# A change to a kernel

A Trainium2 kernel in Tile. Each change is traced through the code before it is run; then its result is given, and at the end why.

## The inputs

From the reference program:

~~~python
D_MODEL = 1024
BATCH = 1
SEQ = 2048
DEPTH = 1
DEC_BATCH = 1
DEC_SEQ = 512
PAST_LEN = 128
GRID_W = 64
D_MIX = D_MODEL
N_MIXERS = 4
GROUP_W = D_MIX // N_MIXERS
HEAD_DIM = 64
GROUP_HEADS = GROUP_W // HEAD_DIM
EPS = 1e-6
SGU_CHUNK = 128
DN_HEADS = GROUP_HEADS
DN_DK = HEAD_DIM
DN_DV = HEAD_DIM
DN_CHUNK = 64
CONV_K = 5
DN_CONV_CH = DN_HEADS * (2 * DN_DK + DN_DV)
ATT_HEADS = GROUP_HEADS
ATT_KV_HEADS = 2
ATT_QBLOCK = 128
ROPE_THETA = 10000.0
ROPE_AXIS_DIM = HEAD_DIM // 2
ROPE_FREQS = ROPE_AXIS_DIM // 2
POOL_WINDOWS = (2, 4, 8, 16)
POOL_GROUP = GROUP_W // len(POOL_WINDOWS)
IN_WIDTHS = (
    GROUP_W, GROUP_W, GROUP_W,
    DN_HEADS * DN_DK, DN_HEADS * DN_DK, DN_HEADS * DN_DV,
    DN_HEADS * DN_DV, 2 * DN_HEADS, 2 * DN_HEADS,
    ATT_HEADS * HEAD_DIM, ATT_KV_HEADS * HEAD_DIM,
    ATT_KV_HEADS * HEAD_DIM, ATT_HEADS * HEAD_DIM,
    GROUP_W, GROUP_W,
)
IN_COLS = sum(IN_WIDTHS)
kernel_name = "hybrid_parallel_group_encoder"
~~~

## The kernel

This version passes the check below. Parts that the changes do not touch are left out, as marked.

~~~python
from contextlib import ExitStack
import concourse.bass as bass
import concourse.tile as tile
from concourse import mybir
from concourse._compat import with_exitstack
F32 = mybir.dt.float32
F16 = mybir.dt.float16
I32 = mybir.dt.int32
AF = mybir.ActivationFunctionType
ALU = mybir.AluOpType
AX = mybir.AxisListType
PSUM = bass.MemoryType.PSUM
DRAM = bass.MemoryType.DRAM
WS = 256.0
IWS = 1.0 / WS
MS = 1.0 / 16.0
EPS = 1e-6
KSC = 16.0
SSC = 8.0
DSC = 16.0
KNOW = False
EARLY = 4
RP = 500000
NAA = 3
MAGIC = float(0x5F3759DF)
class Trunk:
    BANKS = dict(A=("a0", "a1"), B=("b0", "b1"), C=("c",), D=("d0", "d1"), E=("e",),
                 S=("a0", "a1", "b1"), O=("b0",), M=("c", "d1", "d0"), X=("e",), P=("a0", "a1", "e"),
                 AA=("a0", "a1", "d0"), NA=("a0", "a1"), B0=("b0", "b1", "c", "e"), S0=("a0", "a1"), M0=("c", "b1"), X0=("e",),
                 M2=("c", "d1"), X1=("e", "d0"), X2=("e", "d0", "a0", "a1", "b1", "c"), S2=("a0", "a1", "b1"))
    def __init__(self, tc, NP, NS, ins, outs):
        self.tc, self.nc = tc, tc.nc
        self.I, self.O = ins, outs
        self.turn, self.pools = {}, []
        self.NP, self.NS = NP, NS
        self.T = NP + NS
        self.NB, self.NT = self.T // 512, self.T // 128
        self.seqs = [(0, NP), (NP, NS)]
        self.first = {s // 512 for s, n in self.seqs}
        self.last = {(s + n) // 512 - 1 for s, n in self.seqs}
    def rsqrt_pool(self, pool, y, x, shape, tag):
        G, V = self.nc.gpsimd, self.nc.vector
        t = pool.tile(shape, F32, tag=tag + "_t", name=tag + "_t", bufs=2)
        V.tensor_scalar(y.bitcast(I32), x.bitcast(I32), -0.5, MAGIC, op0=ALU.mult, op1=ALU.add)
        for _ in range(3):
            G.tensor_tensor(t, y, y, op=ALU.mult)
            G.tensor_tensor(t, t, x, op=ALU.mult)
            G.tensor_scalar(t, t, -0.5, 1.5, op0=ALU.mult, op1=ALU.add)
            G.tensor_tensor(y, t, y, op=ALU.mult)
    def rsqrt(self, pool, y, x, shape, tag):
        V = self.nc.vector
        t = pool.tile(shape, F32, tag=tag + "_t", name=tag + "_t", bufs=2)
        V.tensor_scalar(y.bitcast(I32), x.bitcast(I32), -0.5, MAGIC, op0=ALU.mult, op1=ALU.add)
        for _ in range(3):
            V.tensor_tensor(t, y, y, op=ALU.mult)
            V.scalar_tensor_tensor(t, t, -0.5, x, op0=ALU.mult, op1=ALU.mult)
            V.scalar_tensor_tensor(y, t, 1.5, y, op0=ALU.add, op1=ALU.mult)
    def pool(self, ctx, name, bufs=1, side="left"):
        p = ctx.enter_context(self.tc.tile_pool(name=name, bufs=bufs, side=side, reuse_waits="tile"))
        self.pools.append((name, p))
        return p
    def split3(self, parts, x, V=None):
        V = V or self.nc.vector
        for i, p in enumerate(parts):
            V.tensor_copy(p, x)
            if i < 2:
                V.tensor_tensor(x, x, p, op=ALU.subtract)
    def bank(self, tag, shape, name):
        g = self.BANKS[tag]
        self.turn[tag] = self.turn.get(tag, -1) + 1
        return self.ps.tile(shape, F32, tag=g[self.turn[tag] % len(g)], name=name, bufs=1)
    def split_w(self, pool, src, cols, tag, stage=None):
        nc = self.nc
        t = pool.tile([128, 2, 8, cols], F16, tag=tag, name=tag)
        for c in range(0, cols, 128):
            n = min(128, cols - c)
            w = self.stage() if stage is None else stage
            nc.sync.dma_start(w[:, :, :n], src[:, c:c + n].rearrange("(k p) c -> p k c", p=128))
            self.split_w_sb(t[:, :, :, c:c + n], w[:, :, :n])
        return t
    def stage(self):
        return self.st.tile([128, 8, 128], F32, tag="wst", name="wst")
    def split_w_sb(self, t, w):
        nc = self.nc
        nc.scalar.activation(t[:, 0], w, AF.Copy, scale=WS)
        nc.vector.scalar_tensor_tensor(t[:, 1], w, WS, t[:, 0], op0=ALU.mult, op1=ALU.subtract)
    def mm_fm(self, ps, w, x):
        pe = self.nc.tensor
        n = 0
        for k in range(8):
            for a, b in ((0, 0), (1, 0), (0, 1)):
                xk = x[k][:, b, :] if isinstance(x, list) else x[:, b, k, :]
                pe.matmul(ps, w[:, a, k, :], xk, start=n == 0, stop=n == 23)
                n += 1
    def mm_fm2(self, ps, w, x, mid=None):
        for k in range(8):
            for p, v in zip(ps, w):
                for i, (a, b) in enumerate(((0, 0), (1, 0), (0, 1))):
                    self.nc.tensor.matmul(p, v[:, a, k, :], x[k][:, b, :], start=k + i == 0, stop=k == 7 and i == 2)
            if mid and k == 3:
                mid()
    def consts(self, ctx):
        tc, nc, I = self.tc, self.nc, self.I
        self.cp = cp = self.pool(ctx, "const")
        self.nw = cp.tile([128, 8], F32, name="nw")
        self.ident = cp.tile([128, 128], F32, name="ident")
        self.ps = ctx.enter_context(tc.tile_pool(name="psum", bufs=1, space=PSUM))
        self.dram = ctx.enter_context(tc.tile_pool(name="dram", bufs=1, space=DRAM))
        NB, NT = self.NB, self.NT
        d = self.dram
        self.XS = [d.tile([128, 2, 8, 512], F16, name=f"xs{b}") for b in range(NB)]
        self.KX = [d.tile([4, 3, 64, 4, 2, 128], F16, name=f"kx{b}") for b in range(NB)]
        self.KV = [d.tile([4, 128, 512], F32, name=f"kv{b}") for b in range(NB)]
        self.MIX = [[d.tile([128, 2, 512], F16, name=f"mix{b}_{f}") for f in range(8)] for b in range(NB)]
        self.DG = [d.tile([128, 1024], F32, name=f"dg{b}") for b in range(NB)]
        self.XL = [d.tile([128, 1024], F32, name=f"xl{b}") for b in range(NB)]
        self.OD = [d.tile([128, 4, 256], F32, name=f"od{b}") for b in range(NB)]
        self.AT = [[d.tile([128, 2, 512], F16, name=f"at{t}_{i}") for i in range(2)] for t in range(NT)]
        self.SZ = [[d.tile([128, 512], F32, name=f"sz{b}_{f}") for f in range(4)] for b in range(NB)]
        self.QS = [d.tile([2, 4, 64, 512], F16, name=f"qs{b}") for b in range(NB)]
        self.KS = [d.tile([2, 2, 64, 512], F16, name=f"ks{b}") for b in range(NB)]
        self.TT = [[d.tile([128, 2, 512], F16, name=f"tt{t}_{i}") for i in range(2)] for t in range(NT)]
        self.DIF = [[d.tile([128, 512], F32, name=f"dif{b}_{f}") for f in range(2)] for b in range(NB)]
        self.MXD = [[d.tile([128, 512], F32, name=f"mxd{b}_{f}") for f in range(2)] for b in range(NB)]
        self.VT = [d.tile([128, 4, 260], F16, name=f"vt{b}") for b in range(NB)]
        self.LCJ = cp.tile([128, NT, 8], F32, name="lcj")
        self.C16 = cp.tile([128, NT, 3, 8], F16, name="c16")
        self.EG = [cp.tile([128, NT, 4], F32, name=f"eg{i}") for i in range(2)]
        self.NEG = [cp.tile([128, NT, 4], F32, name=f"neg{i}") for i in range(2)]
        self.KDS = [cp.tile([128, NT, 4], F32, name=f"kds{i}") for i in range(2)]
        self.EGT = cp.tile([128, NT, 8], F32, name="egt")
        self.RQK = cp.tile([128, NT, 8], F32, name="rqk")
    def load(self, name, shape, src=None, pool=None):
        t = (pool or self.cp).tile(shape, F32, tag=name, name=name)
        self.nc.sync.dma_start(t, self.I[name] if src is None else src)
        return t
    def late_consts(self, p):
        nc, I, cp = self.nc, self.I, self.cp
        load = lambda name, shape: self.load(name, shape, None, p)
        self.convw = load("convw", [128, 6, 5])
        self.ones2 = load("ones2", [128, 2])
# ... lines 142 to 144 left out
        for i, n in enumerate(("negf", "negb")):
            t = cp.tile([128, 128], F16, tag=n + "h", name=n)
            nc.gpsimd.dma_start(t, I[n])
            self.neg.append(t)
        self.id16 = cp.tile([128, 128], F16, name="id16")
        nc.vector.tensor_copy(self.id16, self.ident)
        self.dnw = cp.tile([128, 1], F32, name="dnw")
# ... lines 152 to 154 left out
        self.sel = cp.tile([24, 8], F16, name="sel")
        nc.gpsimd.dma_start(self.sel, I["sel"])
    def phase1(self):
        tc, nc, I = self.tc, self.nc, self.I
        V, A, G, PE = nc.vector, nc.scalar, nc.gpsimd, nc.tensor
        NB = self.NB
        with ExitStack() as ctx:
            P = lambda n, b: self.pool(ctx, n, b, "right")
            xp, ho, sp, rp = P("x1", 5), P("h1o", 1), P("s1", 2), P("raw", 2)
            wp, he, ep, gp = P("w1", 1), P("h1e", 1), P("e1", 2), P("gt", 1)
            W, C = {}, {}
            def get_w(c, stage=None):
                if c not in W:
                    if c == "tm":
                        W[c] = self.split_w(wp, I["wtm"], 400, "wtm")
                    else:
                        W[c] = self.split_w(wp, I["wg1"][:, c * 128:(c + 1) * 128], 128, f"w1_{c}", stage)
                return W[c]
            def sgu_consts():
                C["w"] = sgu = gp.tile([128, 4, 128], F32, name="sgu")
                nc.sync.dma_start(sgu, I["sguT"])
                C["b"] = sgb = gp.tile([128, 2, 128], F32, name="sgb")
                for h in range(4):
                    nc.sync.dma_start(sgb[(h % 2) * 64:(h % 2) * 64 + 64, h // 2, :],
                                      I["sgu_b"][h:h + 1, :].to_broadcast([64, 128]))
            raws, sums = {}, {}
            def row_sums(b):
                ss = sums[b] = sp.tile([128, 4], F32, tag="ssx", name="ssx")
                for tt in range(4):
                    t0 = b * 512 + tt * 128
                    xm = sp.tile([128, 1024], F32, tag="xm", name="xm")
                    nc.sync.dma_start(xm, I["x"][t0:t0 + 128, :])
                    A.activation(xm, xm, AF.Square, accum_out=ss[:, tt:tt + 1])
            def load_x(b):
                xt = []
                def load_xt(k):
                    if b == 0 and k > 4:
                        xk = ep.tile([128, 512], F32, tag="cv", name="xt") if k < 7 else \
                            ep.tile([128, 512], F32, tag="sq", name="xt", bufs=1)
                    else:
                        xk = xp.tile([128, 512], F32, tag="xt", name="xt")
                    nc.sync.dma_start(xk, I["xT"][k * 128:(k + 1) * 128, b * 512:(b + 1) * 512])
                    xt.append(xk)
                if b == 0:
                    r0 = rp.tile([128, 6, 516], F32, tag="raw", name="sq0")
                    x0 = rp.tile([128, 6, 516], F32, tag="raw", name="sq1")
                    sp_ = self.bank("D", [128, 4], "ss0")
                    for k in range(8):
# ... lines 203 to 210 left out
                        for tt in range(4):
                            PE.matmul(sp_[:, tt:tt + 1], sq[:, tt * 128:(tt + 1) * 128], self.ones[:, 0:1],
                                      start=k == 1 and tt == 0, stop=k == 7, skip_group_check=True)
                    nc.sync.dma_start(self.nw, I["norm_w"].rearrange("(k p) -> p k", p=128))
                    nc.sync.dma_start(self.ident, I["ident"])
                    get_w(0)
                    row_sums(1)
                    ss = sp.tile([128, 4], F32, tag="ss0", name="ss0")
                    V.tensor_scalar(ss, sp_, 1.0 / 1024.0, EPS, op0=ALU.mult, op1=ALU.add)
                else:
                    if b > 1:
                        row_sums(b)
                    for k in range(8):
                        load_xt(k)
                    ss = sums.pop(b)
                    V.tensor_scalar(ss, ss, 1.0 / 1024.0, EPS, op0=ALU.mult, op1=ALU.add)
                r = sp.tile([128, 4], F32, tag="rx", name="rx")
# ... lines 228 to 232 left out
                xs = (ho if b % 2 else he).tile([128, 2, 8, 512], F16, tag="xs", name="xs")
                for k in range(8):
# ... lines 235 to 237 left out
                    if k == 3:
                        C["stt"], C["act"] = stt.ins, act.ins
                    (V if b == 0 and k % 2 else G).tensor_tensor(xs[:, 1, k, :], xt[k], xs[:, 0, k, :], op=ALU.subtract)
                nc.sync.dma_start(self.XS[b], xs)
                return xs
            def conv(b):
# ... lines 244 to 246 left out
                for ct in range(6):
                    cv = ep.tile([128, 512], F32, tag="cv", name="cv")
# ... lines 249 to 252 left out
                    if ct < 4:
                        s, pair = 1 - ct // 2, ct % 2
                        dst = cv if s else ep.tile([128, 512], F32, tag=f"k{pair}", name="k", bufs=1)
                        A.activation(dst, cv, AF.Silu)
                        if not s:
                            keys.append(dst)
                        hl = ep.tile([128, 2, 512], F16, tag="hl", name="hl")
                        A.activation(hl[:, 0], dst, AF.Copy, scale=KSC)
                        V.scalar_tensor_tensor(hl[:, 1], dst, KSC, hl[:, 0], op0=ALU.mult, op1=ALU.subtract)
                        for par in range(2):
                            rows = slice(par * 64, par * 64 + 64)
                            for p in range(3):
                                nc.sync.dma_start(self.KX[b][:, p, :, par * 2 + pair, s, :].rearrange("t d f -> d t f"),
                                                  hl[rows, p % 2].rearrange("d (t f) -> d t f", t=4))
                        if not s:
                            continue
                        sq = ep.tile([128, 512], F32, tag="sq", name="sq", bufs=1)
# ... lines 270 to 273 left out
                    else:
                        v = ep.tile([128, 512], F32, tag=f"v{ct}", name="v", bufs=1)
                        C["silu"] = A.activation(v, cv, AF.Silu).ins
                        vs.append(v)
                x8 = ep.tile([128, 4, 8], F32, tag="x8", name="x8")
                V.tensor_scalar(x8[:, :, 4:8], sq_ps, EPS, None, op0=ALU.add)
                kv = ep.tile([128, 4, 2, 4, 64], F32, tag="kv", name="kv", bufs=1)
                heads = lambda x: x.rearrange("p (a b) d -> p a b d", a=2)
                turned = lambda x: x.rearrange("p b a d -> p a b d")
                def turn(t2, parts):
                    tp = self.bank("B", [128, 2, 2, 2, 64], "tp")
                    for i in range(2):
                        for pr in range(2):
                            tt = 2 * t2 + i
                            PE.transpose(tp[:, i, pr].rearrange("p a d -> p (a d)"),
                                         parts[pr][:, tt * 128:(tt + 1) * 128], self.ident)
                    return tp
                for t2 in range(2):
                    tp = turn(t2, keys)
                    sq = ep.tile([128, 2, 4, 64], F32, tag="sq", name="sqk", bufs=1)
# ... lines 294 to 302 left out
                vsc = ep.tile([128, 4, 4], F32, tag="vsc", name="vsc")
# ... lines 304 to 312 left out
            def qkv(b, xs):
                raw = rp.tile([128, 6, 516], F32, tag="raw", name="raw")
# ... lines 315 to 328 left out
            def tmajor(b, xs):
                w = get_w("tm")
                av = ep.tile([128, 4, 256], F32, tag="av", name="av", bufs=1)
                vt = ep.tile([128, 4, 2, 130], F16, tag="vt", name="vt", bufs=1)
# ... lines 333 to 350 left out
                sq = sp.tile([128, 16, 64], F32, tag="xm", name="sqa")
                A.activation(sq.rearrange("p a d -> p (a d)"), av.rearrange("p a d -> p (a d)"), AF.Square)
                s4 = sp.tile([128, 16], F32, tag="s4", name="s4")
                V.tensor_reduce(s4, sq, axis=AX.X, op=ALU.add)
                V.tensor_scalar(s4, s4, 1.0 / 64.0, EPS, op0=ALU.mult, op1=ALU.add)
                r4 = ep.tile([128, 16], F32, tag="r4", name="r4")
# ... lines 357 to 360 left out
            def sgu_mix(b, av):
                for ft in range(2):
                    mx = self.bank("D", [128, 4, 128], "mx")
                    for tt in range(4):
                        for hh in range(2):
                            h = 2 * ft + hh
                            PE.matmul(mx[hh * 64:(hh + 1) * 64, tt, :], av[:, tt, h * 64:(h + 1) * 64],
                                      C["w"][:, h, :], start=True, stop=True)
                    t1 = ep.tile([128, 4, 128], F32, tag="sq", name="t1", bufs=1)
                    V.tensor_tensor(t1, mx, C["b"][:, ft:ft + 1, :].to_broadcast([128, 4, 128]), op=ALU.add)
                    nc.sync.dma_start(self.MXD[b][ft], t1.rearrange("p t i -> p (t i)"))
            self.BA = gp.tile([128, self.NT, 16], F32, name="ba")
            self.ones = gp.tile([128, 128], F32, name="ones")
# ... lines 374 to 376 left out
            early = ho.tile([128, 2, 8, 512], F16, tag="xs", name="early").bitcast(F32).rearrange(
# ... lines 378 to 398 left out
    def gates(self, p):
        tc, nc, I = self.tc, self.nc, self.I
        V, A, G, PE = nc.vector, nc.scalar, nc.gpsimd, nc.tensor
# ... lines 402 to 404 left out
        T = lambda name, shape: p.tile(shape, F32, tag=name, name=name)
# ... lines 406 to 413 left out
        V.tensor_scalar(b, b, 1.0, None, op0=ALU.add)
# ... lines 415 to 417 left out
        V.tensor_tensor(xa, al, bc(dt), op=ALU.add)
        V.scalar_tensor_tensor(e, xa, -1.0, xa, op0=ALU.mult, op1=ALU.min)
        A.activation(e, e, AF.Exp)
        V.tensor_scalar(u, e, 1.0, None, op0=ALU.add)
        A.activation(l, u, AF.Ln)
        V.scalar_tensor_tensor(u, u, -1.0, e, op0=ALU.add, op1=ALU.subtract)
        V.tensor_tensor(l, l, u, op=ALU.subtract)
        V.scalar_tensor_tensor(l, xa, 0.0, l, op0=ALU.max, op1=ALU.add)
# ... lines 426 to 429 left out
        V.tensor_tensor(rk2, rk, rk, op=ALU.mult)
# ... lines 431 to 455 left out
    SRC = ("bz0", "bz1", "QA", "QB", "C", "D", "cz0", "cz1", "dz0", "dz1", "au0", "au1", "az0", "az1")
    def fold(self):
        nc, I, G, PE, A = self.nc, self.I, self.nc.gpsimd, self.nc.tensor, self.nc.scalar
        self.late = []
        self.W2, self.folded, self.nw2 = {}, {}, 0
        bd = self.wp.tile([128, 2, 128], F32, name="bd")
        G.memset(bd, 0.0)
        for g in range(4):
            r = slice((g % 2) * 64, (g % 2) * 64 + 64)
            nc.sync.dma_start(bd[r, g // 2, r], I["pool_w"][g])
        self.bd = bd
    def weights(self, *names):
        nc, I, PE, A = self.nc, self.I, self.nc.tensor, self.nc.scalar
# ... lines 469 to 475 left out
        for n in names:
            self.W2[n] = self.wp.tile([128, 2, 8, 128], F16, tag=f"w2_{self.nw2 % 5}", name="w2")
# ... lines 478 to 494 left out
    def phase2(self, names, ep, shared, after=None):
        tc, nc, I = self.tc, self.nc, self.I
        V, A, G, PE = nc.vector, nc.scalar, nc.gpsimd, nc.tensor
        NB, W = self.NB, self.W2
        second = "QA" not in names
        tags = "A" if shared else "X"
        if not second:
            wp = self.wp
            qw = wp.tile([128, 4], F32, name="qw")
# ... lines 504 to 506 left out
            pedge = wp.tile([128, 2, 2, 8], F32, name="pedge")
            nc.sync.dma_start(pedge, I["pedge"])
            pinv = wp.tile([128, 2], F32, name="pinv")
            nc.sync.dma_start(pinv, I["pinv"])
            rexp, blk = [], wp.tile([128, 8], F32, name="blk")
            nc.sync.dma_start(blk, I["blk"])
            for h in (4, 2):
                rexp.append(wp.tile([3 * h, 128], F16, name=f"rexp{h}"))
                nc.gpsimd.dma_start(rexp[-1], I[f"rexp{h}"])
            self.psc = wp.tile([128, 2], F32, name="psc")
            nc.sync.dma_start(self.psc, I["pool_scale"].rearrange("(f p) -> p f", p=128))
        def tmp(name, bufs=4):
            return ep.tile([128, 528], F32, tag="tmp", name=name, bufs=bufs)
        def tmp512(name):
            return tmp(name, 4)[:, 0:512]
        pools = {}
        def gate(n, xs, dst, tags):
            acc = self.bank(tags, [128, 512], "accz")
            self.mm_fm(acc, W[n], xs)
            A.activation(dst, acc, AF.Tanh, scale=0.5 * IWS)
            V.scalar_tensor_tensor(dst, dst, 1.0, acc, op0=ALU.add, op1=ALU.mult)
        def norm_sums(sq, h):
            sb = self.bank("NA", [128, 512], "ssp")
            for tt in range(4):
                PE.matmul(sb[:, tt * h:tt * h + h], sq[:, tt * 128:tt * 128 + 128], blk[:, 0:4] if h == 4 else blk[:, 4:6],
                          start=True, stop=True)
            s = ep.tile([128, 4, h], F32, tag=f"s{h}", name="s")
            V.tensor_scalar(s.rearrange("p t h -> p (t h)"), sb[:, 0:4 * h], 1.0 / 64.0, EPS, op0=ALU.mult, op1=ALU.add)
            r = ep.tile([128, 4, h], F32, tag=f"r{h}", name="r")
            self.rsqrt_pool(ep, r, s, [128, 4, h], f"r{h}")
            r16 = ep.tile([128, 4, 3, h], F16, tag=f"r16{h}", name="r16")
            self.split3([r16[:, :, i, :] for i in range(3)], r, G)
            return r16
        def norm_turn(r16, h):
            sb = self.bank("NA", [128, 512], "turned")
            for tt in range(4):
                PE.matmul(sb[0:3 * h, tt * 128:tt * 128 + 128], r16[:, tt].rearrange("p i h -> p (i h)"), self.id16,
                          start=True, stop=True)
            rt = ep.tile([12, 512], F16, tag="rt16", name="rt16", bufs=1)
            A.activation(rt[0:3 * h], sb[0:3 * h, :], AF.Copy)
            return rt
        def norm_spread(rt, h):
            rb = self.bank("NA", [128, 512], "rb")
            PE.matmul(rb, rexp[0 if h == 4 else 1], rt[0:3 * h], start=True, stop=True)
            return rb
# ... lines 552 to 557 left out
                def add(o, i, r, a, c, w):
                    n = 512 + 2 * w
                    j = 8 - w
                    G.tensor_tensor(o[r, j:j + n], i[r, j - a:j - a + n], i[r, j + c:j + c + n], op=ALU.add)
# ... lines 562 to 580 left out
        def store_qk(dst, s):
            if s.shape[2] == 2:
                for half in range(2):
                    for hl in range(2):
                        nc.sync.dma_start(dst[hl, :, half * 32:half * 32 + 32, :], s[:, hl, half, :])
            else:
                for half in range(2):
                    for hl in range(2):
                        nc.sync.dma_start(dst[hl, :, half * 32:half * 32 + 32, :], s[half * 64:half * 64 + 64, hl, 0, :])
        def rope_q(b, a, c, cs):
# ... lines 591 to 597 left out
            s = ep.tile([128, 2, 2, 512], F16, tag="qk16", name="q16", bufs=1)
# ... lines 599 to 602 left out
        def finish_k(b, kt, ks, rt, cs):
            with tc.high_priority(offset=4000000):
                rb = norm_spread(rt, 2)
                V.scalar_tensor_tensor(kt, kt, qw[:, 2:3], rb, op0=ALU.mult, op1=ALU.mult)
                V.scalar_tensor_tensor(ks, ks, qw[:, 3:4], rb, op0=ALU.mult, op1=ALU.mult)
            G.tensor_tensor(kt, kt, cs[:, 0], op=ALU.mult)
            G.tensor_tensor(ks, ks, cs[:, 1], op=ALU.mult)
            G.tensor_tensor(kt, kt, ks, op=ALU.add)
            s = ep.tile([128, 2, 2, 512], F16, tag="qk16", name="k16", bufs=1)[:, :, 0:1]
            A.activation(s[:, 0, 0], kt, AF.Copy)
            G.tensor_tensor(s[:, 1, 0], kt, s[:, 0, 0], op=ALU.subtract)
            store_qk(self.KS[b], s)
        late = self.late
        for b in range(NB):
# ... lines 617 to 619 left out
            for k in range(8):
                x = self.xp.tile([128, 2, 512], F16, tag="xs2", name="xs2", bufs=8)
# ... lines 622 to 650 left out
            def col(n):
                acc = self.bank("AA" if b < NAA else "A", [128, 512], "accq")
                self.mm_fm(acc, W[n], xs)
                return acc
            raw = [ep.tile([128, 528], F32, tag=f"raw{f}", name="rawp") for f in range(2)]
            q = [ep.tile([128, 512], F32, tag=f"q{i}", name="q", bufs=1) for i in range(2)]
            kt, ks = [ep.tile([128, 512], F32, tag=f"k{i}", name="k", bufs=1) for i in range(2)]
# ... lines 658 to 673 left out
            def turn():
                with urgent():
                    mid["r"] = norm_turn(rq, 4)
# ... lines 677 to 692 left out
            cs = ep.tile([128, 2, 512], F32, tag="cs", name="cs", bufs=1)
            nc.sync.dma_start(cs, I["rope"][:, :, t0:t0 + 512])
            rope_q(b, q[0], q[1], cs)
            def k_sums(st={}, a=(b, kt, ks), sqk=sqk, cs=cs):
                with urgent():
                    st["r"] = norm_sums(sqk, 2)
                def turn():
                    with urgent():
                        st["r"] = norm_turn(st["r"], 2)
                late.extend([turn, lambda: finish_k(*a, st["r"], cs)])
# ... lines 703 to 719 left out
    def phase3(self, kp, ap, post):
        tc, nc, I = self.tc, self.nc, self.I
        V, A, G, PE, NB = nc.vector, nc.scalar, nc.gpsimd, nc.tensor, self.NB
        with ExitStack() as ctx:
            wp, ep = self.pool(ctx, "wo"), self.pool(ctx, "e3", 2, "right")
            wo = []
            for k in range(8):
                t = wp.tile([128, 2, 1024], F16, name=f"wo{k}")
# ... lines 728 to 732 left out
            def w0(b):
                return "0" if b == 0 else "2" if b == self.NB - 1 else ""
            def load_q(b, h):
                qa = ap.tile([128, 512], F16, tag="qa", name="qa")
                qb = ap.tile([65, 512], F16, tag="qb", name="qb")
                for i in range(2):
                    nc.sync.dma_start(qa[i * 64:i * 64 + 64, :], self.QS[b][0, h])
                nc.sync.dma_start(qb[0:64, :], self.QS[b][1, h])
                return qa, qb
            def row_max(seq, b, h):
# ... lines 743 to 746 left out
                mm = ap.tile([128, 4, nsc], F32, tag="mm", name="mm")
# ... lines 748 to 754 left out
                m16 = ap.tile([128, 4], F16, tag="m16", name="m16")
# ... lines 756 to 762 left out
            def attn(seq, b, h, nxt):
                s0, n, KA, KB, vt = seq
                nst, kv = n // 128, h // 2
                if h == 0:
                    ocs[b] = ap.tile([128, 4, 4, 64], F32, tag="oc", name="oc")
                oc = ocs[b]
                qa, qb = qs.pop((b, h))
                O = self.bank("O", [128, 4, 65], "O")
                for st in range(nst):
# ... lines 772 to 775 left out
                    e = ap.tile([128, 512], F32, tag="e", name="e", bufs=4)
                    A.activation(e, sp, AF.Exp)
                    next(nxt, None)
                    p = ap.tile([128, 2, 512], F16, tag="p", name="p", bufs=6)
# ... lines 780 to 787 left out
                rd = ap.tile([128, 4, 1], F32, tag="rd", name="rd")
# ... lines 789 to 794 left out
                for f in range(2):
                    sz = ap.tile([128, 512], F32, tag="sz3", name="sz3")
# ... lines 797 to 803 left out
            def outproj(b):
                mix = []
                for f in range(8):
                    m = ep.tile([128, 2, 512], F16, tag="mx3", name="mx3", bufs=16)
                    nc.sync.dma_start(m, self.MIX[b][f])
                    mix.append(m)
                for tt in range(4):
                    t0 = b * 512 + tt * 128
                    xr = ep.tile([128, 1024], F32, tag="xr", name="xr")
                    nc.sync.dma_start(xr, I["x"][t0:t0 + 128, :])
                    y = ep.tile([128, 1024], F32, tag="y", name="y")
# ... lines 815 to 826 left out
            def load_kv(s0, n):
                KA, KB = [], []
                vt = kp.tile([128, n // 512, 4, 2, 130], F16, tag=f"vt{s0}", name="vt3")
                for b in range(n // 512):
                    nc.sync.dma_start(vt[:, b].rearrange("p t k d -> p t (k d)"), self.VT[s0 // 512 + b])
                for kv in range(2):
                    ka = kp.tile([128, n], F16, tag=f"ka{s0}{kv}", name="ka")
                    kb = kp.tile([65, n], F16, tag=f"kb{s0}{kv}", name="kb")
# ... lines 835 to 845 left out
            for s0, n in self.seqs:
                if True:
                    seq = load_kv(s0, n)
                work += [(seq, b, h) for b in range(s0 // 512, (s0 + n) // 512) for h in range(4)]
            with tc.high_priority(offset=2000000):
                for _ in row_max(*work[0]):
                    pass
            for i, w in enumerate(work):
                with tc.high_priority(offset=2000000):
                    attn(*w, row_max(*work[i + 1]) if i + 1 < len(work) else iter(()))
                if w[2] == 3:
                    with tc.high_priority(offset=3000000):
                        post(w[1])
                    outproj(w[1])
    def run(self):
        tc = self.tc
        self.ropeng = tc.nc.gpsimd
        with ExitStack() as ctx:
            self.consts(ctx)
            self.st = self.pool(ctx, "wst", 2, "right")
            with ExitStack() as c1:
                self.wp = self.pool(c1, "w2", 1, "right")
                self.xp = self.pool(c1, "x2", 1, "right")
                self.phase1()
                with ExitStack() as c2:
                    ep = self.pool(c2, "e2", 2, "right")
                    rp = self.pool(c2, "dr", 1, "right")
                    fp = self.pool(c2, "df"), self.pool(c2, "dq")
                    self.phase2(("QA", "QB", "C", "D", "E"), ep, True)
                    with tc.high_priority(offset=3000000):
                        post = self.deltanet(fp, rp)
                    n = ("az0", "au0", "az1", "au1", "dz0")
# ... lines 878 to 881 left out
                po = self.pool(ctx, "post")
                with ExitStack() as c2, tc.high_priority(offset=1000000):
                    ep = self.pool(c2, "e4", 1, "right")
                    n = ("dz1", "cz0", "cz1", "bz0", "bz1")
                    self.weights(*n)
                    self.phase2(n, ep, False)
            self.phase3(kp, ap, lambda b: post(po, b))
    def front(self, dp, dq):
        nc = self.nc
        V, A, G, PE = nc.vector, nc.scalar, nc.gpsimd, nc.tensor
        TTs = [dp.tile([128, 8, 128], F32, name=f"tt{d}") for d in range(2)]
        Tns = [dp.tile([128, 8, 64], F32, name=f"tn{d}") for d in range(2)]
# ... lines 894 to 896 left out
        def pre(t):
            grp = "B" if done else "B0"
            kx, ky = [dq.tile([128, 4, 2, 128], F16, tag=f"kx{i}", name="kx", bufs=2) for i in range(2)]
# ... lines 900 to 902 left out
            if t % 4 == 0:
# ... lines 904 to 907 left out
                st["ct"] = dq.tile([24, 512], F16, tag="ct", name="ct", bufs=1)
# ... lines 909 to 911 left out
            for d in range(2):
                gp = self.bank(grp, [128, 4, 128], "gp")
                PE.matmul(gp, self.id16, self.neg[d].unsqueeze(1).to_broadcast([128, 4, 128]), start=True, stop=False,
                          skip_group_check=True)
                dt = dq.tile([128, 4, 128], F32, tag="dt", name="dt", bufs=3)
                for u in range(4):
                    PE.matmul(gp[:, u, :], self.sel[:, d * 4 + u:d * 4 + u + 1].to_broadcast([24, 128]), ct,
                              start=False, stop=True, skip_group_check=True)
                for u in range(4):
                    A.activation(dt[:, u, :], gp[:, u, :], AF.Exp, bias=self.LCJ[:, t, d * 4 + u:d * 4 + u + 1])
                dts.append(dt)
            for d in range(2):
                nls.append(dp.tile([128, 4, 128], F32, tag="nl", name="nl", bufs=8 + 2 * EARLY))
            for par in range(2):
                kk = self.bank(grp, [128, 2, 2, 128], "kk")
                for pr in range(2):
                    for x in (kx, ky):
                        PE.matmul(kk[:, pr].rearrange("p s f -> p (s f)"), kx[:, par * 2 + pr, 0, :],
                                  x[:, par * 2 + pr].rearrange("p s f -> p (s f)"), start=x is kx, stop=x is ky)
                us = slice(par * 2, par * 2 + 2)
                for d in range(2):
# ... lines 933 to 936 left out
            for d in range(2):
                nl = nls[d]
                dg = dq.tile([128, 4, 32], F32, tag="dg", name="dg", bufs=2)
# ... lines 940 to 947 left out
                at = dq.tile([128, 2, 512], F16, tag="at16", name="at16", bufs=2)
# ... lines 949 to 952 left out
        def lanes(tds):
            L = len(tds) * 16
            b = tds[0][0] // 4
            done.append(b)
            nf = dp.tile([128, 1056], F32, tag="lnl", name="lnl", bufs=1)
            xf = dp.tile([128, 1056], F32, tag="lx", name="lx", bufs=1)
            sq = lambda t: t[:, 0:1024].rearrange("p (a b) -> p a b", b=32)
            halves = lambda t: t.rearrange("p (h x) -> p h x", x=528)[:, :, 0:512].rearrange(
                "p h (a b) -> p h a b", b=32)[:, :, :, 0:16]
            nl, xt, nh, xh = sq(nf), sq(xf), halves(nf), halves(xf)
# ... lines 963 to 965 left out
            def dot(out, x, y, shape):
                tmp = dp.tile([128, 1024], F32, tag="ltmp", name="ltmp", bufs=1)
                n = shape[1] * shape[2] * shape[3]
                t = tmp[:, 0:n].rearrange("p (a b c) -> p a b c", a=shape[1], b=shape[2])
                V.tensor_tensor(t, x.to_broadcast(shape), y.to_broadcast(shape), op=ALU.mult)
                V.tensor_reduce(out, t, axis=AX.X, op=ALU.add)
# ... lines 972 to 980 left out
        def levels(t, d):
            nls = [st.pop((t + j, d)) for j in range(2)]
            TT, Tn = TTs[d], Tns[d]
            at = lambda j, rows, cols: nls[j // 4][rows, j % 4, cols]
            d32 = dp.tile([128, 8, 32], F32, tag=f"d32{d}", name="d32", bufs=1)
            for j in range(2):
# ... lines 987 to 989 left out
            if d == 0:
                tnd = dp.tile([128, 8, 32], F32, tag="tnd", name="tnd", bufs=1)
# ... lines 992 to 1000 left out
            P = d
            for j in range(2):
                B = 2 * P + j
# ... lines 1004 to 1006 left out
            z1 = dp.tile([128, 8, 64], F32, tag=f"z{d}", name="z1", bufs=1)[:, :, 0:32]
# ... lines 1008 to 1032 left out
            z2 = dp.tile([128, 8, 64], F32, tag=f"z{d}", name="z2", bufs=1)
# ... lines 1034 to 1042 left out
            t16 = dp.tile([128, 2, 8, 128], F16, tag="tt16", name="tt16", bufs=1)
# ... lines 1044 to 1048 left out
    def recurrence(self, dp):
        nc = self.nc
        V, A, G, PE = nc.vector, nc.scalar, nc.gpsimd, nc.tensor
        S = {}
        done = {}
        def rec(t, d, seq):
            b, tt = t // 4, t % 4
            kx = dp.tile([128, 4, 2, 128], F16, tag="kx3", name="kx3", bufs=2)
            nc.sync.dma_start(kx.rearrange("p h s f -> p (h s f)"),
                              self.KX[b][tt, 0:2].rearrange("p d h s f -> (p d) (h s f)"))
            kv = dp.tile([128, 2, 4, 64], F32, tag="kv2", name="kv2", bufs=2)
            nc.sync.dma_start(kv.rearrange("p s h d -> p (s h d)"), self.KV[b][tt])
            at, TT = [dp.tile([128, 2, 4, 128], F16, tag=n, name=n, bufs=2) for n in ("at2", "tt2")]
# ... lines 1062 to 1064 left out
            k16 = dp.tile([128, 2, 4, 2, 64], F16, tag="kd16", name="kd16", bufs=2)
# ... lines 1066 to 1068 left out
            G.tensor_tensor(k16[:, 1], kv[:, 0].unsqueeze(2).to_broadcast([128, 4, 2, 64]), k16[:, 0], op=ALU.subtract)
            s = S.get((seq, d))
            up = self.bank("D", [128, 512], "up")
            ks = up.rearrange("p (q h d) -> p q h d", q=2, h=4)
            o = dp.tile([128, 4, 64], F32, tag="o", name="o", bufs=3)
            PAIRS = ((0, 0), (0, 1), (1, 0))
            each = lambda x: x.unsqueeze(2).to_broadcast([128, 4, 64])
            s2 = dp.tile([128, 4, 64], F32, tag=f"S{d}", name="S", bufs=2)
            if s is not None:
                s16 = dp.tile([128, 2, 4, 64], F16, tag=f"s16{d}", name="s16", bufs=1)
                A.activation(s16[:, 0], s, AF.Copy, scale=SSC)
                V.scalar_tensor_tensor(s16[:, 1], s, SSC, s16[:, 0], op0=ALU.mult, op1=ALU.subtract)
                for q in range(2):
                    for h in range(4):
                        for i in range(2):
                            PE.matmul(ks[:, q, h, :], kx[:, h, q, :], s16[:, i, h, :], start=i == 0, stop=i == 1)
                V.tensor_tensor(o, ks[:, 0], each(self.NEG[d][:, t, :]), op=ALU.mult)
                V.tensor_tensor(kv[:, 1], o, kv[:, 1], op=ALU.add)
                V.tensor_tensor(o, ks[:, 1], each(self.EG[d][:, t, :]), op=ALU.mult)
                G.tensor_tensor(s2, s, each(self.EGT[:, t, d * 4:d * 4 + 4]), op=ALU.mult)
            r = kv[:, 1]
            r16, v16 = [dp.tile([128, 2, 4, 64], F16, tag=n, name=n, bufs=2) for n in ("r16", "v16")]
            A.activation(r16[:, 0], r, AF.Copy, scale=DSC)
            V.scalar_tensor_tensor(r16[:, 1], r, DSC, r16[:, 0], op0=ALU.mult, op1=ALU.subtract)
            av, su = ks[:, 0], ks[:, 1]
            for h in range(4):
                for n, (a, c) in enumerate(PAIRS):
# ... lines 1096 to 1098 left out
            for h in range(4):
                for n, (a, c) in enumerate(PAIRS):
                    PE.matmul(su[:, h, :], k16[:, a, h].rearrange("p i d -> p (i d)"), v16[:, c, h, :], start=n == 0, stop=n == 2)
            if s is not None:
                V.scalar_tensor_tensor(s2, su, 1.0 / DSC ** 2, s2, op0=ALU.mult, op1=ALU.add)
            else:
                V.tensor_scalar(s2, su, 1.0 / DSC ** 2, None, op0=ALU.mult)
            S[seq, d] = s2
            for h in range(4):
                for n, (a, c) in enumerate(PAIRS):
                    PE.matmul(av[:, h, :], at[:, a, h, :], v16[:, c, h, :], start=n == 0, stop=n == 2)
            if s is not None:
                V.scalar_tensor_tensor(o, av, 1.0 / DSC, o, op0=ALU.mult, op1=ALU.add)
            else:
                V.tensor_scalar(o, av, 1.0 / DSC, None, op0=ALU.mult)
            second = t in done
            if second:
                ol = dp.tile([128, 4, 64], F32, tag="ol", name="ol", bufs=1)
# ... lines 1117 to 1121 left out
        def post(dp, b):
            ob = dp.tile([128, 4, 4, 64], F32, tag="ob", name="ob", bufs=1)
            nc.sync.dma_start(ob.rearrange("p t h d -> p t (h d)"), self.OD[b])
            m = dp.tile([128, 4, 4], F32, tag="om", name="om", bufs=2)
            for i in range(2):
                sq = dp.tile([128, 8, 64], F32, tag="szb", name="osq", bufs=1)
# ... lines 1128 to 1133 left out
            s = dp.tile([128, 4, 4], F32, tag="os", name="os", bufs=2)
            self.rsqrt(dp, s, m, [128, 4, 4], "os")
            V.tensor_tensor(s, s, rq, op=ALU.mult)
            ob3 = ob.rearrange("p t h d -> p (t h) d")
            G.tensor_tensor(ob3, ob3, s.rearrange("p t h -> p (t h)").unsqueeze(2).to_broadcast([128, 16, 64]), op=ALU.mult)
            for f in range(2):
                sz = dp.tile([128, 512], F32, tag="szb", name="szb", bufs=1)
# ... lines 1141 to 1145 left out
                V.scalar_tensor_tensor(sz, tp, self.dnw, sz, op0=ALU.mult, op1=ALU.mult)
                self.store_mix(dp, b, 2 + f, sz, 2.0 ** -9)
        return rec, post
    def deltanet(self, fp, rp):
        tc = self.tc
        pre, lanes, levels = self.front(*fp)
        step, post = self.recurrence(rp)
        order, recs = [], []
        for q, (s0, n) in enumerate(self.seqs):
            k, b0 = n // 512, s0 // 512
            lo, hi = 0, k - 1
            while lo <= hi:
                order.append(b0 + lo)
                if hi != lo:
                    order.append(b0 + hi)
                lo, hi = lo + 1, hi - 1
            f = [(4 * b0 + i, 0, q) for i in range(4 * k)]
            r = [(4 * b0 + i, 1, q) for i in range(4 * k - 1, -1, -1)]
            recs += [f, r]
        ready = set()
        for t in range(4):
            pre(4 * order[0] + t)
        for i, b in enumerate(order):
            tds = [(4 * b + t, d) for t in range(4) for d in range(2)]
            lanes(tds)
            nxt = list(range(4 * order[i + 1], 4 * order[i + 1] + 4)) if i + 1 < len(order) else []
            for t, m in ((0, EARLY), (2, 4)):
                while nxt and len(nxt) > 4 - m:
                    pre(nxt.pop(0))
                for d in range(2):
                    levels(4 * b + t, d)
            ready.add(b)
            go = True
            while go:
                go = False
                for r in recs:
                    if r and r[0][0] // 4 in ready:
                        with tc.high_priority(offset=RP) if r[0][1] and not r[0][2] else ExitStack():
                            step(*r.pop(0))
                        go = True
        return post
    def store_mix(self, pool, b, f, y, scale, shared=False):
        nc = self.nc
        if shared:
            m = pool.tile([128, 2, 2, 512], F16, tag="qk16", name="mixs", bufs=1)[:, 0]
        else:
            m = pool.tile([128, 2, 512], F16, tag="mixs", name="mixs", bufs=2)
        nc.scalar.activation(m[:, 0], y, AF.Copy, scale=scale * MS)
        nc.vector.scalar_tensor_tensor(m[:, 1], y, scale * MS, m[:, 0], op0=ALU.mult, op1=ALU.subtract)
        nc.sync.dma_start(self.MIX[b][f], m)
def host_arrays(np, inp):
    g = {k: np.asarray(v) for k, v in inp.items()}
    xp, xs = g["x_prompt"][0], g["x_sample"][0]
    NP, NS = xp.shape[0], xs.shape[0]
# ... lines 1200 to 1228 left out
    out["dn_norm_w"] = g["dn_norm_w"][0]
    qx = lambda part: np.concatenate([h * 64 + a * 32 + part * 16 + np.arange(16) for h in range(4) for a in range(2)])
    cat = [W["bz"], W["cq"][:, qx(0)], W["cq"][:, qx(1)], W["ck"][:, qx(0)[:64]], W["ck"][:, qx(1)[:64]], W["cz"], W["dz"], W["au"], W["az"]]
    out["wg2"] = np.concatenate(cat, 1)
    out["wdxT"] = W["dx"].T
    out["pool_w"], out["pool_scale"] = g["pool_w"][0], g["pool_scale"][0]
    qn, kn = g["q_norm_w"][0], g["k_norm_w"][0]
    wcol = lambda v, part: v[qx(part) % 64]
    k0, k1 = (wcol(kn, i)[:64] for i in range(2))
    out["qkw"] = np.stack([wcol(qn, 0), wcol(qn, 1), np.concatenate([k0, k1]), np.concatenate([k1, k0])], 1)
# ... lines 1239 to 1249 left out
    out["rexp4"] = np.tile(blk[:, 0:4].T, (3, 1))
    out["rexp2"] = np.tile(blk[:, 4:6].T, (3, 1))
    out["sel"] = np.tile(np.eye(8, dtype=f4), (3, 1))
# ... lines 1253 to 1256 left out
    ang = np.tile(ang.reshape(32, n), (4, 1))
# ... lines 1258 to 1260 left out
def kernel(**inputs):
# ... lines 1262 to 1266 left out
    NP, NS, arrays = host_arrays(np, inputs)
    nc = _bacc.Bacc("TRN2", target_bir_lowering=False, num_devices=1)
    ins = {k: nc.dram_tensor("in_" + k, a.shape, _mybir.dt.from_np(a.dtype), kind="ExternalInput").ap()
           for k, a in arrays.items()}
    outs = [nc.dram_tensor(n, (s, 1024), F32, kind="ExternalOutput").ap() for n, s in (("y_prompt", NP), ("y_sample", NS))]
    with _tile.TileContext(nc, schedule_with_timeline_sim=True) as tc:
        Trunk(tc, NP, NS, ins, outs).run()
    r = _run(nc, [{"in_" + k: a for k, a in arrays.items()}], core_ids=[0])
    return tuple(r.results[0][n].reshape(1, -1, 1024) for n in ("y_prompt", "y_sample"))
~~~

## The check

Each version is built for the chip and then run in the instruction-level simulator with its race detector on. The run must end, and the outputs must be finite and agree with the reference within bounds. A version can fail by a data race, a semaphore race, a deadlock, NaN or inf, wrong values, a read of memory that it has not written, or a refusal by the build. The simulator fills memory that was never written with NaN and refuses most reads of bytes that still belong to an earlier tile. Tile gives a tile its slot at its first write; tiles of one tag take their slots in the order in which the code first writes them, while other ready work may be reordered; a deadlock over slots is found when the kernel is built.

## Change 1, to the kernel above

~~~diff
--- before.py
+++ after.py
@@ -20,7 +20,6 @@
 DSC = 16.0
 KNOW = False
 EARLY = 4
-RP = 500000
 NAA = 3
 MAGIC = float(0x5F3759DF)
 class Trunk:
@@ -1175,14 +1174,12 @@
                 for d in range(2):
                     levels(4 * b + t, d)
             ready.add(b)
-            go = True
-            while go:
-                go = False
-                for r in recs:
-                    if r and r[0][0] // 4 in ready:
-                        with tc.high_priority(offset=RP) if r[0][1] and not r[0][2] else ExitStack():
-                            step(*r.pop(0))
-                        go = True
+            while True:
+                go = [r for r in recs if r and r[0][0] // 4 in ready]
+                if len(go) <= (i == len(order) - 2):
+                    break
+                for r in sorted(go, key=lambda r: -len(r))[:2] if i == len(order) - 1 else go:
+                    step(*r.pop(0))
         return post
     def store_mix(self, pool, b, f, y, scale, shared=False):
         nc = self.nc
~~~

### Trace

1. The diff, in order.
 - Hunk 1 deletes the constant `RP`.
 - Hunk 2 replaces the drain loop in `deltanet`. It drops the `tc.high_priority(offset=RP)` wrapper and changes the order in which `step` (that is, `rec`) is called. It leaves work over at `i == len(order) - 2`, and at the last `i` it steps the two longest ready lists. No shape changes. The pool touched is "dr", with tags `S{d}`, `s16{d}`, `kx3`, `kv2`, `at2`, `tt2`, `kd16`, `r16`, `v16`, `o`, `ol`. The PSUM tags `d0`/`d1` are touched through `bank("D", ...)`.

2. `RP`. Its only printed use was in the replaced `with`. Priority moves ready instructions and carries no data dependency, so its removal loses no wait. `run` still wraps `deltanet` in offset 3000000. This hunk closes.

3. Sizes. `SEQ = 2048` and `DEC_SEQ = 512` are read as NP = 2048 and NS = 512. Among the lines of `host_arrays` that print is `NP, NS = xp.shape[0], xs.shape[0]`; the input builder itself is not printed. Then `seqs = [(0, 2048), (2048, 512)]` and NB = 5. For q=0, k=4, lo/hi give 0, 3, 1, 2; for q=1, block 4. `order = [0, 3, 1, 2, 4]`. `recs` is f0 (t 0..15), r0 (t 15..0), f1 (t 16..19), r1 (t 19..16).

4. New loop by hand, early trips.
 - i=0: block 0 is ready, go=[f0], four steps t=0..3, then f0 stands at t=4 in block 1. The bound is `False` = 0, so the loop breaks on an empty list.
 - i=1: block 3, r0 runs 15..12.
 - i=2: block 1, f0 runs 4..7.
 - i=3 = len(order)-2: block 2 is ready. f0 has 8 left and r0 has 12. Eight rounds step both: f0 8..15 and r0 11..4. Then go=[r0], 1 <= 1, break. r0 keeps t=3, 2, 1, 0.
 In the old loop r0 was emptied here.

5. Last trip, i=4. The lists r0, f1, r1 hold 4 each. The sort is stable.
 - Round 1: r0 t=3, f1 t=16.
 - Round 2, lengths 3, 3, 4: r1 t=19, then r0 t=2.
 - Round 3, lengths 2, 3, 3: f1 t=17, r1 t=18.
 - Round 4, lengths 2, 2, 2: r0 t=1, f1 t=18.
 - Round 5, lengths 1, 1, 2: r1 t=17, r0 t=0.
 - Round 6: f1 t=19, r1 t=16.
 Then go is empty, and 0 <= 0 breaks. Does every entry run? It does: 40 steps in all, with each list in its own order.

6. Does the order upset the first/second logic `second = t in done`? For block 0, f0 ran at i=0 and r0 comes second, as before. For block 4, t=16 and t=17 are met first by f1, t=19 and t=18 first by r1, each then second by the other. The roles are those of the old alternation. The store and load through `OD` are partly left out, but each t still gets exactly one first and one second call. Nothing turns up here.

7. Data for the steps: `KX`, `KV`, `AT`, `TT` are DRAM tiles per block or per t, written by `pre` and `levels` or earlier phases. Block 0's were complete at i=0 and nothing recycles them. `EG`, `NEG`, `EGT` are constants of `gates`. A later read finds the same bytes.

8. Tiles that outlive a call. `S[seq, d] = s2` keeps a tile across calls. It is made by `dp.tile([128, 4, 64], F32, tag=f"S{d}", name="S", bufs=2)`. The key has `seq` in it, while the tag has only `d`. r0 and r1 both have d=1, so both chains draw on the two slots of tag `S1`. The question is whether two slots can serve two interleaved chains.

9. Slots of `S1` in the last trip, calling them X and Y. After r0 t=4 the live state is in X.
 - r0 t=3: `s` is X. `G.tensor_tensor(s2, s, each(self.EGT[...]), op=ALU.mult)` is the first write of the new tile and takes Y, which is free because the t=5 state had its last read in step t=4. X has its last readers in this step and is then released.
 - r1 t=19: `S.get((1, 1))` is None, so the first write is `V.tensor_scalar(s2, su, 1.0 / DSC ** 2, None, op0=ALU.mult)`. It takes X.
 - r0 t=2: `s` is Y. Its new s2 needs a third slot. X holds the state of r1 t=19, still to be read by r1 t=18. Y holds `s`, which this same `G.tensor_tensor` reads while it makes the first write of the new tile.

10. Can either slot come free? Y is released only after all its accessors, and one of them is the very instruction waiting for a slot. X is released only after r1 t=18, whose readers include its own `G.tensor_tensor(s2, s, ...)`. That instruction is the first write of the next `S1` tile, which comes after r0 t=2's tile in tag order and itself wants a slot. Even if the order were swapped, both states would be live and each update would need a spare slot. The cycle is closed on every schedule.

11. Was this absent before? In the old loop all of r0 ran at i=3, so one chain per `d` was live: old state plus new state makes two. The final state of r0 had no later reader, so it freed its slot for r1. The same holds now for d=0: f0 ends at i=3 before f1 begins, so `S0` is unharmed.

12. Other tags of `rec`: `s16{d}` with bufs=1 is written and read inside one call, as are `kx3`, `kv2`, `r16`, `v16`. `o` is stored or combined in the call as far as printed. The `D` banks `up` are also finished inside the call; their turn simply alternates. None keeps a tile across steps, so none adds a fault.

13. Weighing: no race or stale read appears, since Tile orders the accesses; slot pressure on `S1` is certain once r0 and r1 interleave. Only the assumed lengths 2048 and 512 carry doubt, since two long sequences would not leave r0 over. The forecast is a slot deadlock over `S1`, found while the kernel is built, at the update of r0 t=2.

Verdict before the run: it deadlocks (chance of passing: 4 in 100).

### Result

The version deadlocked.

~~~text
DeadlockException: Deadlock detected!
Tile ol_11003 (needed by I-11004, InstDMACopy from kernel.py::1116) is waiting for a slot of tag 'ol' (without tag= or offset=, a tile's tag is its name) of pool 'dr' (bufs=1); all of that tag's slots are held by ol_10751.
Tile S_10683 (needed by I-10706, InstTensorTensor from kernel.py::1087) is waiting for a slot of tag 'S1' of pool 'dr' (bufs=2); all of that tag's slots are held by S_10477, S_10623.
Tile up_10850 (needed by I-10856, InstMatmult from kernel.py::1083) is waiting for a slot of tag 'd0' of pool 'psum' (bufs=1); all of that tag's slots are held by up_10681.
Tile kx3_11007 (needed by I-11008, InstDMACopy from kernel.py::1056) is waiting for a slot of tag 'kx3' (without tag= or offset=, a tile's tag is its name) of pool 'dr' (bufs=2); all of that tag's slots are held by kx3_10838, kx3_10921.
Tile tt2_11012 (needed by I-11014, InstDMACopy from kernel.py::1062) is waiting for a slot of tag 'tt2' (without tag= or offset=, a tile's tag is its name) of pool 'dr' (bufs=2); all of that tag's slots are held by tt2_10843, tt2_10926.
Tile kv2_11009 (needed by I-11010, InstDMACopy from kernel.py::1059) is waiting for a slot of tag 'kv2' (without tag= or offset=, a tile's tag is its name) of pool 'dr' (bufs=2); all of that tag's slots are held by kv2_10840, kv2_10923.
Tile at2_10925 (needed by I-10927, InstDMACopy from kernel.py::1061) is waiting for a slot of tag 'at2' (without tag= or offset=, a tile's tag is its name) of pool 'dr' (bufs=2); all of that tag's slots are held by at2_10673, at2_10842.
Tile wst_13272 (needed by I-13273, InstDMACopy from kernel.py::728) is waiting for a slot of tag 'wst' (without tag= or offset=, a tile's tag is its name) of pool 'wst' (bufs=2); all of that tag's slots are held by wst_13262, wst_13267.
Tile sp_15348 (needed by I-15349, InstMatmult from kernel.py::773) is waiting for a slot of tag 'a0' of pool 'psum' (bufs=1); all of that tag's slots are held by sp_15273.
[cut]
~~~

## Trying a fix

Steps 8 to 10 found it: S_10683 waits at line 1087 for tag 'S1' (bufs=2), held by S_10477 and S_10623, the states of chains r0 and r1. The ol, up, kx3 and other 'dr' lines queue behind it; the message is cut. A third S1 slot is needed.

~~~diff
--- before.py
+++ after.py
@@ -1073,5 +1073,5 @@
             PAIRS = ((0, 0), (0, 1), (1, 0))
             each = lambda x: x.unsqueeze(2).to_broadcast([128, 4, 64])
-            s2 = dp.tile([128, 4, 64], F32, tag=f"S{d}", name="S", bufs=2)
+            s2 = dp.tile([128, 4, 64], F32, tag=f"S{d}", name="S", bufs=2 + d)
             if s is not None:
                 s16 = dp.tile([128, 2, 4, 64], F16, tag=f"s16{d}", name="s16", bufs=1)
~~~

Two live backward states and one new state fit in three slots. Each update then releases its old state before the next S1 write needs a slot, so program order can always proceed. S0 serves one chain at a time and keeps two. The cost is 4 * 64 * 4 = 1024 bytes per partition in pool 'dr'; the space left there is not printed, which is the main risk. Left-out lines of rec are the smaller one. Chance of passing: 87 in 100.

The patched version was refused by the build.

~~~text
ValueError: Not enough space for pool "dq" with 20 kb per partition, max_allocated=0 in MemoryType.SB. There was 19.4375 kb per partition left
  Pool allocated at kernel.py:58
  line 1270, in kernel: Trunk(tc, NP, NS, ins, outs).run()
  line 862, in run: with ExitStack() as ctx:
~~~

### A second try, on top of the first

The run shows that the first patch fell short: the build stopped at pool allocation, before the slot scheduling could be tested again. bufs=2 + d added one [128, 4, 64] F32 slot, 4 * 64 * 4 = 1024 bytes per partition, to 'dr'. Pool 'dq', opened after it, needs 20 KB and finds 19.4375 KB. Without the added slot 20.4375 KB would be left, so only 0.4375 KB is spare. A repair has to serve r0 and r1 within the original four state slots. In the last trip three chains live: r0, f1 and r1. Their three states and one new state make four, but tags S0 and S1 split the slots two and two, so the slot spare in S0 cannot serve S1. One tag with bufs=4 supplies it. The dictionary key (seq, d) still keeps the chains apart.

~~~diff
--- before.py
+++ after.py
@@ -1073,5 +1073,5 @@
             PAIRS = ((0, 0), (0, 1), (1, 0))
             each = lambda x: x.unsqueeze(2).to_broadcast([128, 4, 64])
-            s2 = dp.tile([128, 4, 64], F32, tag=f"S{d}", name="S", bufs=2 + d)
+            s2 = dp.tile([128, 4, 64], F32, tag="S", name="S", bufs=4)
             if s is not None:
                 s16 = dp.tile([128, 2, 4, 64], F16, tag=f"s16{d}", name="s16", bufs=1)
~~~

The four slots take 4 KiB, as S0 and S1 did before, so 'dq' should fit with 0.4375 KB to spare. At most three states live before any step, and its new state takes the fourth slot; the old one is then released. First writes follow code order, so no cycle remains. The risks are a left-out line of rec that uses tag 'S', or a second fault of the new step order that the deadlock hid. Chance of passing: 90 in 100.

The patched version passed the check.

The last run confirms that four shared state slots end the deadlock and that `dq` fits; the patched version was not run on a chip. It cures the fault and keeps the new step order. What it gives up is the separation by `d`: forward and backward states now take slots in one order. The first try's "up, kx3 and other 'dr' lines" misplaces `up`, whose pool is 'psum'. The second try's "has to serve r0 and r1 within the original four state slots" is too strict: space freed elsewhere could also have paid for a fifth.

## Why change 1 failed

Slots are handed out at first write, in code order within a tag, as the stated check has it. An update whose first write reads the old state needs a spare slot beside every live state of its tag. The old loop kept tag `S1` within its two slots by emptying r0 before r1 began. The refused try adds a second rule: every slot of an SBUF pool also counts in the SBUF total that the pools opened while it is still open must fit into.

On a chip. The build stops while the instructions are being ordered, so no program exists and nothing reaches a chip.

The trace in hindsight. Steps 8 to 10 decided it: they name tag `S1`, its two slots, the `G.tensor_tensor` update and r0 t=2 as the blocked call. The ids agree: S_10623 to S_10683 is 60 apart, a short first call followed by the next one, while the full calls at kx3_10838, kx3_10921 and kx3_11007 are 83 and 86 apart. One sentence of step 11 is false: it says that in the old loop all of r0 ran at i=3, but r0 t=15 to 12 ran at i=1, and only t=11 to 0 ran at i=3. The conclusion stands, since r0 was still emptied before r1 began. Step 3 rested on input lengths whose builder is not printed; the first result supports 2048 and 512 without proving them. Step 6 rested partly on the left-out `OD` lines. The trace named no second fault, and the patched version showed none once its slots fitted; the refusal in between came from the first try's added slot.

To carry over. When a change to call order lets two chains that carry a tile across calls run interleaved, check whether the tile's tag separates them as the dictionary key does. Count one slot per live state, plus one for any update that reads the old tile while first writing the new. Before adding a slot, check the space left, and whether tags that each hold a spare could share one.
